# A change to a kernel

A Trainium2 kernel in Tile. Each change is traced through the code before it is run; then its result is given, and at the end why.

## The inputs

From the reference program:

~~~python
D_MODEL = 2048
BATCH = 1
SEQ = 512
DEPTH = 2
DEC_BATCH = 8
DEC_SEQ = 1
PAST_LEN = 2048
PAGE_SIZE = 128
ATT_WIDTH = D_MODEL // 2
RWKV_WIDTH = D_MODEL - ATT_WIDTH
HEAD_DIM = 64
N_Q_HEADS = ATT_WIDTH // HEAD_DIM
N_KV_HEADS = 4
GQA_GROUP = N_Q_HEADS // N_KV_HEADS
KV_WIDTH = N_KV_HEADS * HEAD_DIM
WINDOW = 128
BLOCK = WINDOW
ROT_DIM = HEAD_DIM // 4
ROPE_THETA = 500000.0
RW_HEAD = 64
RW_HEADS = RWKV_WIDTH // RW_HEAD
DECAY_LORA = 64
ICLR_LORA = 64
NORM_EPS = 1e-5
GN_EPS = 64e-5
NEG_BIG = -1e30
Q_OFF = 0
KA_OFF = Q_OFF + ATT_WIDTH
VA_OFF = KA_OFF + KV_WIDTH
R_OFF = VA_OFF + KV_WIDTH
KR_OFF = R_OFF + RWKV_WIDTH
VR_OFF = KR_OFF + RWKV_WIDTH
WD_OFF = VR_OFF + RWKV_WIDTH
AD_OFF = WD_OFF + DECAY_LORA
GA_OFF = AD_OFF + ICLR_LORA
GR_OFF = GA_OFF + ATT_WIDTH
IN_WIDTH = GR_OFF + RWKV_WIDTH
SHIFT_DIM = GA_OFF - R_OFF
kernel_name = "hymba_swa_sink_rwkv7_adaln_step"
_drawn_inputs = setup_inputs
def setup_inputs(seed: int = 0) -> dict:
    key = jax.random.key(seed)
    ks = jax.random.split(key, 25)
    f32 = jnp.float32
    def nrm(k, shape, s):
        return jax.random.normal(k, shape, f32) * s
    return {
        "x_prompt": nrm(ks[0], (BATCH, SEQ, D_MODEL), 1.0),
        "x_sample": nrm(ks[1], (DEC_BATCH, DEC_SEQ, D_MODEL), 1.0),
        "cache_k": nrm(ks[2], (DEPTH, DEC_BATCH, WINDOW, N_KV_HEADS, HEAD_DIM), 1.0),
        "cache_v": nrm(ks[3], (DEPTH, DEC_BATCH, WINDOW, N_KV_HEADS, HEAD_DIM), 1.0),
        "state_wkv": nrm(ks[4], (DEPTH, DEC_BATCH, RW_HEADS, RW_HEAD, RW_HEAD), 1.0),
        "state_shift": nrm(ks[5], (DEPTH, DEC_BATCH, SHIFT_DIM), 1.0),
        "c_prompt": nrm(ks[6], (BATCH, D_MODEL), 1.0),
        "c_sample": nrm(ks[7], (DEC_BATCH, D_MODEL), 1.0),
        "norm_g": 1.0 + nrm(ks[8], (DEPTH, D_MODEL), 0.01),
        "w_ada": nrm(ks[9], (DEPTH, D_MODEL, 3 * D_MODEL), 0.5 * D_MODEL ** -0.5),
        "b_ada": nrm(ks[10], (DEPTH, 3 * D_MODEL), 0.01),
        "w_in": nrm(ks[11], (DEPTH, D_MODEL, IN_WIDTH), D_MODEL ** -0.5),
        "mu_shift": jax.random.uniform(ks[12], (DEPTH, SHIFT_DIM), f32),
        "w0": nrm(ks[13], (DEPTH, RWKV_WIDTH), 0.5),
        "w_decay": nrm(ks[14], (DEPTH, DECAY_LORA, RWKV_WIDTH), 0.1),
        "a0": nrm(ks[15], (DEPTH, RWKV_WIDTH), 0.1),
        "w_iclr": nrm(ks[16], (DEPTH, ICLR_LORA, RWKV_WIDTH), 0.1),
        "k_k": 1.0 + nrm(ks[17], (DEPTH, RWKV_WIDTH), 0.1),
        "k_a": 1.0 + nrm(ks[18], (DEPTH, RWKV_WIDTH), 0.1),
        "r_k": nrm(ks[19], (DEPTH, RW_HEADS, RW_HEAD), 0.1),
        "ln_w": 1.0 + nrm(ks[20], (DEPTH, RWKV_WIDTH), 0.1),
        "ln_b": nrm(ks[21], (DEPTH, RWKV_WIDTH), 0.01),
        "sinks": nrm(ks[22], (DEPTH, N_Q_HEADS), 0.5),
        "w_out": nrm(ks[23], (DEPTH, D_MODEL, D_MODEL), D_MODEL ** -0.5),
        "final_g": 1.0 + nrm(ks[24], (D_MODEL,), 0.01),
    }
def setup_inputs(seed=0):
    import zlib
    import numpy as np
    out = dict(_drawn_inputs(seed))
    spreads = {}
    factors = {'norm_g': 4.019, 'ln_w': 2.931, 'ln_b': 21.444, 'sinks': 30.631, 'final_g': 31.186}
    for name, (base, spread) in spreads.items():
        noise = np.random.default_rng([zlib.crc32(name.encode()), seed]).standard_normal(out[name].shape)
        drawn = base * np.exp(spread * noise) if base else spread * noise
        out[name] = __import__('jax').numpy.asarray(drawn.astype(out[name].dtype))
    for name, factor in factors.items():
        out[name] = (out[name] * factor).astype(out[name].dtype)
    return out
~~~

## The kernel

This version passes the check below. Parts that the changes do not touch are left out, as marked.

~~~python
from contextlib import ExitStack
import numpy as np
import concourse.bass as bass
import concourse.tile as tile
from concourse import mybir
from concourse._compat import with_exitstack
F32 = mybir.dt.float32
F32R = mybir.dt.float32r
AF = mybir.ActivationFunctionType
ALU = mybir.AluOpType
AX = mybir.AxisListType
PSUM = bass.MemoryType.PSUM
DRAM = bass.MemoryType.DRAM
L = 2
D = 2048
KT = 16
T = 512
B = 8
N = T + B
NH = N // 2
SHT = 25
EPS = 1e-5
GN_EPS = 64e-5
NW2 = 68
RAWS = 4
DEC = float(np.exp(-0.5))
T_LORA = 0
T_R, T_KR, T_VR = 1, 2, 3
T_K = 25
T_V = 27
T_Q = 29
T_GR = 37
T_GA = 45
NT = 53
P_MU = 0
P_KK = 25
P_KA = 33
P_RK = 41
P_W0 = 49
P_A0 = 57
P_LNW = 65
P_LNB = 73
P_NG = 81
P_BADA = 97
P_SINK = 145
P_SINKS = 161
NP = 162
C_ID = 0
C_WM = 128
C_AM = 256
C_SEL = 512
C_ID64 = 640
C_ZM = 704
C_RST = 712
C_RC = C_RST + N
C_RS = C_RC + N
C_IDX = C_RS + N
NC = C_IDX + 256
C_BONES = NC
C_CMAT = NC + 128
C_ROT = NC + 256
KO = [8, 9, 10, 11, 12, 13, 14, 15, 0, 1, 2, 3, 4, 5, 6, 7]
EARLY = 3
RF = 4
RELOAD = 4
QA = 5
QS = [(P, m) for P in range(2) for m in range(4)]
def _order():
    o = [("L",)] + [("P", 0, i) for i in range(3)] + [("R", p) for p in range(RF)]
    between = [("R", p) for p in range(RF, 8)] + [("A", i) for i in range(EARLY)]
    for p in range(1, 8):
        o += [("P", p, i) for i in range(3)] + between[p - 1:p]
    o += between[7:]
    o += [("K", 0), ("V", 0), ("K", 1), ("V", 1)]
    for i, q in enumerate(QS):
        o.append(("Q",) + q)
        if i == QA:
            o.append(("A", EARLY))
    o += [("A", i) for i in range(EARLY + 1, 8)]
    return o
ORDER = _order()
SIDE = 1
DIST = 8
SEQ = 14
ELT = 4
LOG = 30
INV = 95
DEPTH = 3
RMS = 24
HQ = 4
LEAD0 = 3
GROUP = 2
HT = 3
PY = (2, 5)
AHEAD = 14
PN = (2,)
ADDED = 20
NR = 4
GATEGAP = 11
ADAGAP = 40
ADQ = 3
FIRST = 7
LEAD = 4
LEADGAP = 8
W = [0, 0, 8, 8, 12, 12, 12, 24, 8, 12, 4, 16, 4, 4, 30, 4, 4, 4, 4, 4, 4, 4, 8, 8, 8, 6, 24, 24, 95, 8, 4, 4, 14, 14, 14, 12, 12, 16, 30, 8, 12, 12, 4, 20, 12, 30, 8, 30, 8, 12, 4, 8, 20, 8, 12, 12, 12, 4, 8, 30, 24, 8, 12, 12, 8, 8, 8, 4, 16, 8, 30, 4, 12, 7, 4, 8, 12, 6, 12, 6]
class Side:
    def __init__(self):
        self.active = []
        self.count = 0
        self.last = 0
    def add(self, gen):
        self.active.append([self.count, gen])
        return self.active[-1]
    def run(self, item):
        try:
            w = next(item[1])
        except StopIteration:
            self.active.remove(item)
            return
        item[0] = self.count + (w or DIST)
    def tick(self):
        self.count += 1
        if self.count - self.last < SIDE or not self.active:
            return
        item = min(self.active, key=lambda x: x[0])
        if item[0] <= self.count:
            self.last = self.count
            self.run(item)
    def drain(self, until=None):
        while self.active and not (until and until()):
            item = min(self.active, key=lambda x: x[0])
            self.count = max(self.count, item[0])
            self.run(item)
@with_exitstack
def body(ctx, tc, xt, ct, consts, pars, wada, win, wout, lora, sst, swkv, ck, cv, cvn, fing,
         o_y, o_kp, o_vp, o_sp, o_sh, o_ks, o_vs, o_vn, o_ss):
    nc = tc.nc
    ve, se, ge, pe, sy = nc.vector, nc.scalar, nc.gpsimd, nc.tensor, nc.sync
    cpool = ctx.enter_context(tc.tile_pool(name="const", bufs=1))
    wp = ctx.enter_context(tc.tile_pool(name="wp", bufs=4))
    lay = ctx.enter_context(tc.tile_pool(name="lay", bufs=1))
    wk = ctx.enter_context(tc.tile_pool(name="wk", bufs=1))
    sm = ctx.enter_context(tc.tile_pool(name="sm", bufs=4))
    accp = ctx.enter_context(tc.tile_pool(name="accp", bufs=2, space=PSUM))
    psp = ctx.enter_context(tc.tile_pool(name="psp", bufs=4, space=PSUM))
    dp = ctx.enter_context(tc.tile_pool(name="dp", bufs=2, space=DRAM))
    ctx.enter_context(tc.manual_schedule())
    side = Side()
    def t2(shape, name, dt=F32):
        return wk.tile(shape, dt, tag="t2", name=name, bufs=NW2)
    def ps1(name):
        return psp.tile([128, 512], F32, tag="ps", name=name)
    def v2(ap):
        return ap.rearrange("p (a b) -> p a b", a=2)
    cs = t2([128, KT * 32], "cs")
    sy.dma_start(out=cs.rearrange("p (k r) -> p k r", r=32), in_=ct)
    cst = cpool.tile([128, NC], F32, name="cst")
    par = cpool.tile([128, L, NP], F32, name="par")
    fg = cpool.tile([128, KT], F32, name="fg")
    sy.dma_start(out=cst[:, 0:128], in_=consts[:, 0:128])
    sy.dma_start(out=par, in_=pars.rearrange("l p c -> p l c"))
    x0 = []
    for k in range(KT):
        x = t2([128, N], "x")
        sy.dma_start(out=x, in_=xt[:, k])
        x0.append(x)
    xs0 = lay.tile([128, KT, B], F32, tag="xs", name="xs", bufs=1)
    one = cpool.tile([128, 1], F32, name="one")
    ve.memset(one, 1.0)
    ident = cst[:, C_ID:C_ID + 128]
    wmask = cst[:, C_WM:C_WM + 128]
    amask = cst[:, C_AM:C_AM + 256]
    selm = cst[:, C_SEL:C_SEL + 128]
    id64 = cst[:, C_ID64:C_ID64 + 64]
    zmask = cst[:, C_ZM:C_ZM + 8].rearrange("p (a m) -> p a m", a=2)
    rst = cst[:, C_RST:C_RST + N]
    rc = cst[:, C_RC:C_RC + N]
    rs = cst[:, C_RS:C_RS + N]
    idx = cst[:, C_IDX:C_IDX + 256].rearrange("p (j t) -> p j t", j=8)
    cT = cpool.tile([128, KT, 32], F32, name="cT")
    ch = t2([128, KT * 32], "ch")
    se.activation(out=ch, in_=cs, func=AF.Tanh, scale=0.5)
    ve.scalar_tensor_tensor(out=ch, in0=ch, scalar=1.0, in1=cs, op0=ALU.add, op1=ALU.mult)
    ve.tensor_scalar(out=cT, in0=ch.rearrange("p (k r) -> p k r", r=32), scalar1=0.5, scalar2=None,
                     op0=ALU.mult)
    hsel = cpool.tile([128, 2], F32, name="hsel")
    sel = cpool.tile([128, 3, 128], F32R, name="sel")
    bones, cmat, rotm = sel[:, 0], sel[:, 1], sel[:, 2]
    bia = cpool.tile([128, 1], F32, name="bia")
    ve.memset(bia, 64 * GN_EPS)
    mhalf = cpool.tile([128, 8], F32, name="mhalf")
    ve.memset(mhalf, -0.5)
    omu = cpool.tile([128, L, SHT], F32, name="omu")
    hwa = cpool.tile([128, L, 16], F32, name="hwa")
    hka = cpool.tile([128, L, 8], F32, name="hka")
    oka = cpool.tile([128, L, 8], F32, name="oka")
    lnw8 = cpool.tile([128, L, 8], F32, name="lnw8")
    nsk = cpool.tile([128, L, 17], F32, name="nsk")
    def derive(mats):
        ve.tensor_copy(hsel, mats[:, 0, 0:128:64])
        ve.tensor_copy(sel, mats)
        ve.tensor_scalar(out=omu, in0=par[:, :, P_MU:P_MU + SHT], scalar1=-1.0, scalar2=1.0,
                         op0=ALU.mult, op1=ALU.add)
        ve.tensor_scalar(out=hwa, in0=par[:, :, P_W0:P_W0 + 16], scalar1=0.5, scalar2=None, op0=ALU.mult)
        ve.tensor_scalar(out=hka, in0=par[:, :, P_KA:P_KA + 8], scalar1=0.5, scalar2=None, op0=ALU.mult)
        ve.tensor_scalar(out=oka, in0=hka, scalar1=-1.0, scalar2=1.0, op0=ALU.mult, op1=ALU.add)
        ve.tensor_scalar(out=lnw8, in0=par[:, :, P_LNW:P_LNW + 8], scalar1=8.0, scalar2=None, op0=ALU.mult)
        ve.tensor_scalar(out=nsk, in0=par[:, :, P_SINK:P_SINK + 17], scalar1=-1.0, scalar2=None, op0=ALU.mult)
    mbd = [[cpool.tile([128, 128], F32, name=f"mbd{i}{j}") for j in range(2)] for i in range(2)]
    for i in range(2):
        for j in range(2):
            ge.memset(mbd[i][j], 0.0)
    mods = [lay.tile([128, 3, KT, 9], F32, tag="mod", name=f"mod{l}", bufs=2) for l in range(L)]
    x1 = dp.tile([128, KT, N], F32, tag="x1", name="x1", bufs=1)
    yd = dp.tile([L, 128, 8, N], F32, tag="yd", name="yd", bufs=1)
    gd = dp.tile([L, 128, KT, N], F32, tag="gd", name="gd", bufs=1)
    def ada(l, blocks, w, ahead, gap):
        mod = mods[l]
        jobs = [(n, k) for n in blocks for k in range(KT)]
        raws = {}
        def load(i):
            if i < len(jobs):
                n, k = jobs[i]
                raws[i] = [t2([128, 512], "rawa") for _ in range(w // 128)]
                for j, raw in enumerate(raws[i]):
                    c = 4 * w * n + 512 * j
                    sy.dma_start(out=raw, in_=wada[l, k * 128:(k + 1) * 128, c:c + 512])
        for i in range(ahead):
            load(i)
        yield gap
        for i, (n, k) in enumerate(jobs):
            if k == 0:
                ap = ps1("adps")
            raw = raws.pop(i)
            for g in range(4):
                pe.matmul(ap[32 * g:32 * g + 32, 0:w], cT[:, k, :],
                          raw[g] if w == 512 else raw[0][:, 128 * g:128 * g + 128],
                          start=(k == 0), stop=(k == KT - 1))
            load(i + ahead)
            if k < KT - 1:
                yield gap
                continue
            asb = t2([128, 512], "asb")
            se.copy(out=asb[:, 0:w], in_=ap[:, 0:w])
            yield W[2]
            q = n * w // 512
            tp = ps1("adT")
            for j in range(w // 128):
                pe.transpose(tp[:, 128 * j:128 * j + 128], asb[:, 128 * j:128 * j + 128], ident)
            for j in range(w // 128):
                ts = slice(j, 16, 4) if w == 512 else slice(4 * (n % 4), 4 * (n % 4) + 4)
                m = mod[:, q, ts]
                bada = par[:, l, P_BADA + 16 * q:P_BADA + 16 * q + 16]
                ve.tensor_tensor(
                    out=m, in0=tp[:, 128 * j:128 * j + 128].rearrange("p (g r) -> p g r", r=32)[:, :, 0:9],
                    in1=bada[:, ts].unsqueeze(2).to_broadcast([128, 4, 9]), op=ALU.add)
                if q == 1:
                    ve.tensor_scalar(out=m, in0=m, scalar1=1.0, scalar2=None, op0=ALU.add)
                    ve.tensor_tensor(out=m, in0=m, in1=par[:, l, P_NG:P_NG + 16][:, ts].unsqueeze(2)
                                     .to_broadcast([128, 4, 9]), op=ALU.mult)
            yield W[3]
    number = {"L": lambda: T_LORA, "P": lambda p, i: 1 + 3 * p + i, "K": lambda i: T_K + i, "V": lambda i: T_V + i,
              "Q": lambda P, m: T_Q + 4 * P + m, "R": lambda i: T_GR + i, "A": lambda i: T_GA + i}
    tiles = [number[it[0]](*it[1:]) for it in ORDER]
    wsrc = [src for l in range(L) for src in [win[l, t] for t in tiles] + [wout[l, t] for t in range(KT)]]
    wseq = []
    for b, n in ((0, FIRST), (NT + KT, 2)):
        wseq += [(b + i, q) for q in range(4) for i in range(n)]
        wseq += [(b + i, q) for i in range(n, NT + KT) for q in range(4)]
        wseq += [(b + i, q, 1) for i in range(NT + KT - HT, NT + KT) for q in range(4)]
    held = [(NT + KT + i, q) for q in range(HQ) for i in range(2)]
    raws, his, splits = {}, {}, {}
    def load_w(n):
        if n < len(wseq):
            i, q = wseq[n][:2]
            raws[n] = wp.tile([128, 4, 128], F32, tag="raw", name="raw", bufs=RAWS)
            sy.dma_start(out=raws[n], in_=wsrc[i][:, 4 * q:4 * q + 4, :])
    def head_w(n):
        if n < len(wseq):
            if wseq[n] in held:
                his[n] = t2([128, 512], "whi", F32R).rearrange("p (k c) -> p k c", k=4)
            else:
                his[n] = wp.tile([128, 4, 128], F32R, tag="hi", name="hi", bufs=DEPTH + 1)
            se.copy(out=his[n], in_=raws[n])
    def split_w(n):
        if n < len(wseq):
            hi = his.pop(n)
            head_w(n + 1)
            if wseq[n] in held:
                lo = t2([128, 512], "wlo", F32R).rearrange("p (k c) -> p k c", k=4)
            else:
                lo = wp.tile([128, 4, 128], F32R, tag="lo", name="lo", bufs=DEPTH)
            ve.tensor_tensor(out=lo, in0=raws.pop(n), in1=hi, op=ALU.subtract)
            splits[wseq[n]] = (n, hi, lo)
            load_w(n + RAWS)
    def acc_tile(name):
        return accp.tile([128, 2, 512], F32, tag="acc", name=name)
# ... lines 298 to 311 left out
    def gemm(i, hh, hl, name):
        ps = acc_tile(name)
        for q in range(4):
            quarter(ps, (i, q), hh, hl)
        return ps[:, :, 0:NH]
    def part(i, q, hh, hl, sums):
        ps = acc_tile("psS")
        quarter(ps, (i, q), hh, hl, 4 * q, 4 * q + 4)
        if q == 0:
            sums[i] = t2([128, N], "part")
            se.copy(out=v2(sums[i]), in_=ps[:, :, 0:NH])
        else:
            ve.tensor_tensor(out=v2(sums[i]), in0=v2(sums[i]), in1=ps[:, :, 0:NH], op=ALU.add)
    def high(x):
        a = t2([128, N], "xhi", F32R)
        se.copy(out=a, in_=x)
        return a
    def low(x, a):
        b = t2([128, N], "xlo", F32R)
        ve.tensor_tensor(out=b, in0=x, in1=a, op=ALU.subtract)
        return a, b
    def sums(lhsT, ab, h, name):
        p = ps1(name)
        for i in range(2):
            pe.matmul(p[:, 0:NH], lhsT, ab[i][:, h * NH:(h + 1) * NH], start=(i == 0), stop=(i == 1))
        return p[:, 0:NH]
    def sumsq(k, x, acc):
        sq = t2([128, N], "sq")
        se.activation(out=sq, in_=x, func=AF.Square)
        if k == 0:
            ve.tensor_copy(acc, sq)
        else:
            ve.tensor_tensor(out=acc, in0=acc, in1=sq, op=ALU.add)
    def rms(acc, h, rstd):
        c0 = h * NH
        ps = ps1("rms")
        for n in range(2):
            pe.matmul(ps[:, n:n + 1], acc[:, c0 + 128 * n:c0 + 128 * n + 128], one, start=True, stop=True)
        pe.matmul(ps[0:NR, 2:3], acc[:, c0 + 256:c0 + NH], one, start=True, stop=True)
        v = sm.tile([128, 4], F32, tag="rmsv", name="rmsv", bufs=2)
        ve.memset(v, 1.0)
# ... lines 353 to 355 left out
        r = sm.tile([128, 4], F32, tag="rmsr", name="rmsr", bufs=2)
# ... lines 357 to 368 left out
    def norm(l, rstd, xb, xs, ks, hh, hl, done, c0=0, c1=T):
# ... lines 370 to 378 left out
        def scaled(k):
            xns[k] = t2([128, T], "xn")
            o, x, m = xns[k][:, c0:c1], xb[k][:, c0:c1], mod[:, 1, k, 0:1]
            if k % 4 in PN:
                ge.tensor_tensor(out=o, in0=x, in1=rstd[:, c0:c1], op=ALU.mult)
                ge.tensor_scalar(out=o, in0=o, scalar1=m, scalar2=None, op0=ALU.mult)
            else:
                ve.scalar_tensor_tensor(out=o, in0=x, scalar=m, in1=rstd[:, c0:c1], op0=ALU.mult, op1=ALU.mult)
# ... lines 387 to 404 left out
    def layer(l, hh, hl, xprev, xnext, start, prepare, after):
        mod = mods[l]
        base = l * (NT + KT)
        sstl = lay.tile([128, SHT, B], F32, tag="sst", name="sstl", bufs=1)
        sy.dma_start(out=sstl, in_=sst[l])
        stash = lay.tile([128, SHT, 9], F32, tag="stash", name="stash", bufs=1)
        dw = lay.tile([128, N], F32R, tag="dw", name="dw")
        da = lay.tile([128, N], F32R, tag="da", name="da")
        ysa = lay.tile([128, 8, B], F32, tag="ysa", name="ysa")
        gsa = lay.tile([128, 8, B], F32, tag="gsa", name="gsa")
        yb = {}
        yo = {}
        def shifted(ps, j, m):
            prev = t2([128, 528], "prev")
            ve.memset(prev[:, 0:1], 0.0)
            se.copy(out=v2(prev[:, 1:N + 1]), in_=ps)
            ve.tensor_copy(stash[:, j, :], ps[:, 1, NH - 9:NH])
            se.activation(out=v2(m), in_=ps, func=AF.Identity, scale=omu[:, l, j:j + 1])
            yield W[4]
            ve.tensor_copy(prev[:, T:N], sstl[:, j, :])
            ve.scalar_tensor_tensor(out=m, in0=prev[:, 0:N], scalar=par[:, l, P_MU + j:P_MU + j + 1], in1=m,
                                    op0=ALU.mult, op1=ALU.add)
        def lora_in(ps):
            dm = t2([128, N], "dm")
            yield from shifted(ps, 24, dm)
            yield W[5]
            se.activation(out=dm[0:64], in_=dm[0:64], func=AF.Tanh)
            se.copy(out=dw[0:64], in_=dm[0:64])
            se.copy(out=da[64:128], in_=dm[64:128])
            yield W[6]
            ve.tensor_tensor(out=dw[64:128], in0=dm[0:64], in1=dw[0:64], op=ALU.subtract)
            ve.tensor_tensor(out=da[0:64], in0=dm[64:128], in1=da[64:128], op=ALU.subtract)
        def chain(p, lw, r, kr, v):
            pc = lambda c: par[:, l, c + p:c + p + 1]
            yield W[7]
            smp = sm.tile([128, 6, B], F32, tag="smp", name="smp", bufs=3)
            rbd = sm.tile([128, B, 2], F32, tag="rbd", name="rbd", bufs=2)
# ... lines 442 to 460 left out
            rns = low(rn, rnh)
            ve.tensor_scalar(out=sg, in0=sg, scalar1=1.0, scalar2=None, op0=ALU.add)
            pi = sg
            ve.tensor_tensor_scan(out=pi, data0=rst, data1=sg, initial=0.0, op0=ALU.mult, op1=ALU.add)
            yield W[11]
            rn2 = rn
            for h in range(2):
                pp = sums(bones, rns, h, "kkn")
                ve.tensor_scalar(out=rn2[:, h * NH:(h + 1) * NH], in0=pp, scalar1=1e-24, scalar2=None,
                                 op0=ALU.max)
                yield W[12]
# ... lines 472 to 478 left out
            pend8 = sm.tile([128, 8], F32, tag="pend", name="pend", bufs=3)
# ... lines 480 to 520 left out
            d1 = dp.tile([2, 16, 32, 32], F32, tag="d1", name="d1")
# ... lines 522 to 543 left out
            f = wk.tile([128, 32, 32], F32, tag="inv", name="f", bufs=1)
            for j in range(4):
                ge.dma_start(out=f[j:128:4], in_=d1.rearrange("b c s t -> (b c) s t"))
            xi = wk.tile([128, 8, 32], F32, tag="xi", name="xi", bufs=1)
            ge.tensor_copy(xi, idx)
            tmp = wk.tile([128, 8, 31], F32, tag="invt", name="tmp", bufs=1)
            kbt = []
            sv = []
            for s in range(31):
# ... lines 553 to 564 left out
                if s == 5:
                    ps = ps1("vsT")
                    pe.transpose(ps[0:B, 0:128], smp[:, 4], ident)
                    vrow = sm.tile([B, 128], F32, tag="vrow", name="vrow", bufs=2)
                    se.copy(out=vrow, in_=ps[0:B, 0:128])
                    d3 = dp.tile([B, 128], F32, tag="d3", name="d3")
# ... lines 571 to 582 left out
            d2 = dp.tile([2, 16, 32, 32], F32, tag="d2", name="d2")
# ... lines 584 to 595 left out
            for h in range(2):
                x1s.append(sm.tile([128, 8, 32], F32, tag="x1", name="x1", bufs=2))
# ... lines 598 to 613 left out
            for c in range(8):
# ... lines 615 to 631 left out
                rr = sm.tile([128, 128], F32, tag="rr", name="rr", bufs=2)
                ve.tensor_copy(rr[64:128], rp)
                yield W[32]
                if c:
                    mp = sm.tile([128, 128], F32, tag="mp", name="mp", bufs=2)
# ... lines 637 to 650 left out
                for h in range(2):
# ... lines 652 to 655 left out
                    else:
                        ve.tensor_scalar(out=m1[hs, hs], in0=mn[hs], scalar1=pend8[hs, c:c + 1],
                                         scalar2=None, op0=ALU.mult)
                se.copy(out=y[:, 64 * c:64 * c + 64], in_=yp)
                yield W[34]
# ... lines 661 to 736 left out
        def keys(P, ps):
# ... lines 738 to 740 left out
            kS[P] = lay.tile([128, B], F32, tag=f"ks{P}", name="ks")
# ... lines 742 to 753 left out
        def values(P, ps):
# ... lines 755 to 758 left out
            vs = lay.tile([128, B], F32, tag=f"vs{P}", name="vs")
# ... lines 760 to 768 left out
        def attend(P, m, ps):
# ... lines 770 to 792 left out
            for n0 in range(0, 4, 2):
                s = []
                mx = sm.tile([128, 2, 4], F32, tag="mx", name="mx", bufs=4)
                es = sm.tile([128, 2, 4], F32, tag="es", name="es", bufs=4)
                for u in range(2):
# ... lines 798 to 812 left out
                    yield W[53]
                ve.tensor_scalar(out=mx[:, :, 0:2], in0=mx[:, :, 0:2], scalar1=-1.0, scalar2=None, op0=ALU.mult)
                ve.tensor_tensor(out=es[:, :, 0:2], in0=mx[:, :, 0:2],
                                 in1=nsk[:, l, col:col + 2].unsqueeze(2).to_broadcast([128, 2, 2]), op=ALU.subtract)
# ... lines 817 to 825 left out
                for i in range(2):
                    s0 = 128 if n0 + i == 0 else 0
                    for u in range(2):
                        ve.tensor_scalar(out=s[u][:, i, s0:256], in0=s[u][:, i, s0:256],
                                         scalar1=es[:, u, 2 + i:3 + i], scalar2=None, op0=ALU.mult)
                yield W[55]
                ptbs = []
# ... lines 833 to 856 left out
            yb[k] = ya
            if k < EARLY:
                gr = t2([128, N], "gr")
                sy.dma_start(out=gr, in_=gd[l, :, k])
# ... lines 861 to 866 left out
        def attend_samples():
            sy.dma_start(out=o_vs[l], in_=cvn[l, :, 1:128, :])
            pn = sm.tile([128, B], F32, tag="pn", name="pn", bufs=1)
            osb = sm.tile([128, 2, B, 4], F32, tag="osb", name="osb", bufs=1)
            osp = sm.tile([128, 2, B, 4], F32, tag="osp", name="osp", bufs=1)
            kc, vc = {}, {}
            def load(b):
                if b < B:
                    kc[b] = t2([128, 2, 132], "ktc")
                    sy.dma_start(out=kc[b][:, :, 0:128], in_=ck[l, :, :, b, :])
                    vc[b] = t2([128, 256], "vc")
                    sy.dma_start(out=vc[b], in_=cv[l, :, b, :])
            load(0)
            yield W[60]
            for b in range(B):
# ... lines 882 to 893 left out
                st4 = sm.tile([128, 4], F32, tag="st4", name="st4", bufs=4)
# ... lines 895 to 903 left out
                ve.reciprocal(out=st4[:, 3:4], in_=st4[:, 1:2])
                ve.tensor_scalar(out=s[:, 0:129], in0=s[:, 0:129], scalar1=st4[:, 3:4], scalar2=None,
                                 op0=ALU.mult)
                ve.tensor_copy(pn[:, b:b + 1], s[:, 128:129])
# ... lines 908 to 916 left out
                    pe.matmul(po[64 * u:64 * u + 64, 4 * P:4 * P + 4], vc[b][:, 64 * kv:64 * kv + 64],
                              ptb[:, 32 * kv:32 * kv + 4], start=True, stop=True)
                ve.tensor_copy(osp[:, :, b, :], po[:, 0:8].rearrange("p (a m) -> p a m", a=2))
            z = sm.tile([128, 2, B, 4], F32, tag="z", name="z", bufs=1)
            ve.tensor_tensor(out=z, in0=pn.unsqueeze(1).unsqueeze(3).to_broadcast([128, 2, B, 4]),
                             in1=zmask.unsqueeze(2).to_broadcast([128, 2, B, 4]), op=ALU.mult)
            yield W[65]
            bp = ps1("pnb")
            pe.matmul(bp[:, 0:64], selm, z.rearrange("p a b m -> p (a b m)"), start=True, stop=True)
            bv = bp[:, 0:64].rearrange("p (a b m) -> p a b m", a=2, b=B)
            for P in range(2):
                ve.tensor_tensor(out=osb[:, P], in0=bv[:, P], in1=vT[P].unsqueeze(2).to_broadcast([128, B, 4]),
                                 op=ALU.mult)
                ve.tensor_tensor(out=ysa[:, 4 * P:4 * P + 4].rearrange("p m b -> p b m"), in0=osb[:, P],
                                 in1=osp[:, P], op=ALU.add)
            yield from gate_samples()
        def split_samples(k):
            a, b = yo[k]
            ve.tensor_tensor(out=ysa[:, k], in0=ysa[:, k], in1=gsa[:, k], op=ALU.mult)
            se.copy(out=a[:, T:N], in_=ysa[:, k])
            ve.tensor_tensor(out=b[:, T:N], in0=ysa[:, k], in1=a[:, T:N], op=ALU.subtract)
        def split_y(k, y):
            a = t2([128, N], "yh", F32R)
            b = t2([128, N], "yl", F32R)
            w = N if k >= 8 else T
            se.copy(out=a[:, 0:w], in_=y[:, 0:w])
            yield W[66]
            ve.tensor_tensor(out=b[:, 0:w], in0=y[:, 0:w], in1=a[:, 0:w], op=ALU.subtract)
            yo[k] = (a, b)
            if k < 8 and done_s:
                split_samples(k)
        def gate_samples():
            done_s.append(1)
            for k in [k for k in range(8) if k in yo]:
                split_samples(k)
                yield W[67]
        def gate(k, ps):
            th = t2([128, N], "th")
            se.activation(out=v2(th), in_=ps, func=AF.Tanh, scale=0.5)
            yield W[68]
            ve.scalar_tensor_tensor(out=v2(th), in0=v2(th), scalar=1.0, in1=ps, op0=ALU.add, op1=ALU.mult)
            if k < 8:
                ve.tensor_scalar(out=gsa[:, k], in0=th[:, T:N], scalar1=0.5, scalar2=None, op0=ALU.mult)
            if k in yb:
                yield from gated(k, th)
            else:
                sy.dma_start(out=gd[l, :, k], in_=th)
        def gated(k, th):
            ve.scalar_tensor_tensor(out=th[:, 0:T], in0=yb.pop(k), scalar=0.5, in1=th[:, 0:T], op0=ALU.mult,
                                    op1=ALU.mult)
            yield W[69]
            yield from split_y(k, th)
        def reload():
            for k in range(8, KT):
                y = t2([128, N], "yre")
                sy.dma_start(out=y, in_=yd[l, :, k - 8])
                yield W[70]
                yield from split_y(k, y)
                yield W[71]
        def now(gen):
            side.run(side.add(gen))
        pr = {}
        for t, it in enumerate(ORDER):
            kind, i = it[0], it[1:]
            ps = start(t) if t < (2 if l else FIRST) else gemm(base + t, hh, hl, "ps" + kind)
            if kind == "L":
                now(lora_in(ps))
            elif kind == "P":
                pr[i] = t2([128, N], ("r", "kr", "v")[i[1]])
                now(shifted(ps, 8 * i[1] + i[0], pr[i]))
                if i[1] == 0:
                    lw = sm.tile([128, 2, 128], F32, tag="lw", name="lw", bufs=1)
                    sy.dma_start(out=lw, in_=lora[l, :, :, 128 * i[0]:128 * i[0] + 128])
                if i[1] == 2:
                    side.add(chain(i[0], lw, *(pr.pop((i[0], j)) for j in range(3))))
            elif kind == "K":
                side.add(keys(i[0], ps))
            elif kind == "V":
                side.add(values(i[0], ps))
            elif kind == "Q":
                if i == QS[ADQ]:
                    side.add(ada(l, range(8, 12), 128, 2, GATEGAP))
                side.add(attend(*i, ps))
            elif kind == "R":
                now(gate(8 + i[0], ps))
            elif kind == "A":
                if i[0] >= EARLY:
                    side.drain(lambda: i[0] in yb)
                if i[0] == RELOAD:
                    side.drain(lambda: len(done_q) == 8 and len(done_r) == 8)
                    side.add(reload())
                now(gate(i[0], ps))
        sy.dma_start(out=o_sh[l], in_=stash)
        side.drain(lambda: done_s and len(yo) == KT)
        def modulation():
            yield from ada(l + 1, range(2), 512, 2, ADAGAP)
            modulated.append(l + 1)
        if l + 1 < L:
            side.add(modulation())
        acc = lay.tile([128, N], F32, tag="ssq", name="acc", bufs=1)
        xs = lay.tile([128, KT, B], F32, tag="xs", name="xsn", bufs=1)
        yh, yl = [yo[k][0] for k in KO], [yo[k][1] for k in KO]
        xb, xo = [], {}
        added = [0, 0]
        def begin(m):
            xo[m] = t2([128, N], "xo")
            sy.dma_start(out=xo[m], in_=xprev[:, m])
            xb.append(t2([128, N], "xnew"))
        def residual(m, ps, h):
            xn = xb[m]
            c0, c1 = h * NH, NH + h * (T - NH)
            ve.scalar_tensor_tensor(out=xn[:, c0:c1], in0=ps[:, h, 0:c1 - c0], scalar=mod[:, 2, m, 0:1],
                                    in1=xo[m][:, c0:c1], op0=ALU.mult, op1=ALU.add)
            if h:
                ve.tensor_tensor(out=xs[:, m], in0=ps[:, 1, T - NH:NH], in1=mod[:, 2, m, 1:9], op=ALU.mult)
                ve.tensor_tensor(out=xs[:, m], in0=xs[:, m], in1=xo[m][:, T:N], op=ALU.add)
        def finish(m, halves):
            xn = xb[m]
            if halves[-1]:
                ve.tensor_copy(xn[:, T:N], xs[:, m])
                if xnext is not None:
                    sy.dma_start(out=xnext[:, m], in_=xn)
            cols = slice(halves[0] * NH, (halves[-1] + 1) * NH)
            sq = t2([128, N], "sq")
            se.activation(out=sq[:, cols], in_=xn[:, cols], func=AF.Square)
            yield W[72] if m < KT - 1 else 2
            if m:
                ve.tensor_tensor(out=acc[:, cols], in0=acc[:, cols], in1=sq[:, cols], op=ALU.add)
            else:
                ve.tensor_copy(acc, sq)
            for h in halves:
                added[h] += 1
            prepare(m, halves, xn)
        def then(h):
            while added[h] < KT:
                yield 1
            yield ADDED
            yield from after(h, acc, xb, xs)
        for m in range(KT - HT):
            begin(m)
            ps = gemm(base + NT + m, yh, yl, "psO")
            for h in range(2):
                residual(m, ps, h)
            now(finish(m, (0, 1)))
        for h in range(2):
            for m in range(KT - HT, KT):
                if not h:
                    begin(m)
                ps = acc_tile("psO")
                for q in range(4):
                    quarter(ps, (base + NT + m, q) + (1,) * h, yh, yl, halves=(h,))
                residual(m, ps, h)
                now(finish(m, (h,)))
            side.add(then(h))
    first = ada(0, [n for q in range(4) for n in (q, 4 + q)], 128, AHEAD, 0)
    next(first)
    acc = lay.tile([128, N], F32, tag="ssq", name="acc0", bufs=1)
    hh, hl, sums0 = [], [], {}
    def channels(q):
        for i in range(2 * (KT + 1)):
            next(first)
            if q == 0 or i % GROUP == GROUP - 1:
                yield LEADGAP
        yield from norm(0, rstd, x0, xs0, range(4 * q, 4 * q + 4), hh, hl, [])
    def stream():
        for q in range(4):
            yield from channels(q)
    lead = stream()
    for k in range(KT):
        sumsq(k, x0[k], acc)
    for _ in range(LEAD0):
        next(lead)
    rstd = t2([128, N], "rstd")
    roots = [rms(acc, h, rstd) for h in range(2)]
    for g in roots + roots:
        next(g)
    for _ in range(KT + 1 - LEAD0):
        next(lead)
    sy.dma_start(out=xs0, in_=xt[:, :, T:N])
    for n in range(RAWS):
        load_w(n)
    for _ in range(KT):
        next(lead)
    head_w(0)
    split_w(0)
    while not hh:
        next(lead)
    for n in range(1, DEPTH):
        split_w(n)
    while len(hh) < 4:
        next(lead)
    for _ in range(LEAD):
        next(lead)
    side.add(lead)
    for q in range(3):
        for i in range(FIRST):
            if (q, i) == (2, 1):
                mats = t2([128, 3, 128], "mats")
                sy.dma_start(out=mats, in_=consts[:, NC:NC + 384].rearrange("p (i c) -> p i c", i=3))
                sy.dma_start(out=cst[:, 128:NC], in_=consts[:, 128:NC])
                sy.dma_start(out=fg, in_=fing)
            if (q, i) == (2, FIRST - 1):
                derive(mats)
            part(i, q, hh, hl, sums0)
        side.drain(lambda: len(hh) >= 4 * q + 8)
    def start0(t):
        part(t, 3, hh, hl, sums0)
        return v2(sums0.pop(t))
    def after0(h, acc, xb, xs):
        if not h:
            rstd1.append(t2([128, N], "rstd"))
        yield from rms(acc, h, rstd1[0])
        while not modulated:
            yield 1
        yield from norm(1, rstd1[0], xb, xs, range(4 * HQ), hh1, hl1, done[h], h * NH, NH + h * (T - NH))
        if h and HQ < 4:
            yield from norm(1, rstd1[0], xb, xs, range(4 * HQ, KT), hh1, hl1, done[2])
    hh1, hl1, rstd1, modulated, done = [], [], [], [], [[], [], []]
    layer(0, hh, hl, xt, x1, start0, lambda m, halves, xn: None, after0)
    started = [acc_tile("psS"), acc_tile("psS")]
    for h, q in [(h, q) for h in range(2) for q in range(HQ)] + [(2, q) for q in range(HQ, 4)]:
        side.drain(lambda: len(done[h]) >= 4 * (q - HQ * (h == 2)) + 4)
        for i in range(2):
            quarter(started[i], (NT + KT + i, q), hh1, hl1, halves=(0, 1) if h == 2 else (h,))
    def prepare1(m, halves, xn):
        for h in halves:
            if m % 2 == 0:
                out[h].append(t2([128, 2, NH], "yo"))
            ge.tensor_scalar(out=out[h][m // 2][:, m % 2], in0=xn[:, h * NH:h * NH + NH], scalar1=fg[:, m:m + 1],
                             scalar2=None, op0=ALU.mult)
    def after1(h, acc, xb, xs):
        rstd = t2([128, N], "rstd")
        yield from rms(acc, h, rstd)
        for k in range(0, KT, 2):
            o = out[h][k // 2]
            eng = ge if h and k // 2 in PY else ve
            eng.tensor_tensor(out=o, in0=o, in1=rstd[:, h * NH:h * NH + NH].unsqueeze(1).to_broadcast([128, 2, NH]),
                              op=ALU.mult)
            sy.dma_start(out=o_y[:, k:k + 2, h * NH:h * NH + NH], in_=o)
            yield 8
    out = [[], []]
    layer(1, hh1, hl1, x1, None, lambda t: started[t][:, :, 0:NH], prepare1, after1)
    side.drain()
def _q_heads():
    return [[8 * P + 4 * u + m for u in range(2)] for P in range(2) for m in range(4)]
def _columns():
    r = np.arange
    cols = [r(4608, 4736)]
    for p in range(8):
        cols += [o + 128 * p + r(128) for o in (1536, 2560, 3584)]
    cols += [1024 + r(128), 1152 + r(128), 1280 + r(128), 1408 + r(128)]
    heads = [np.concatenate([64 * h + r(64) for h in hs]) for hs in _q_heads()]
    cols += heads
    cols += [5760 + 128 * p + r(128) for p in range(8)]
    cols += [4736 + h for h in heads]
    rows = heads + [1024 + 128 * p + r(128) for p in range(8)]
    return np.concatenate(cols), np.concatenate([rows[k] for k in KO])
def _constants():
    f = np.float32
    c = np.zeros((128, NC + 384), f)
    p = np.arange(128)
    c[:, C_ID:C_ID + 128] = np.eye(128)
    blk = (p[:, None] // 64 == p[None] // 64).astype(f)
    c[:, C_BONES:C_BONES + 128] = blk
    c[:, C_CMAT:C_CMAT + 128] = np.eye(128) - blk / 64
    rot = np.zeros((128, 128), f)
    for u in range(2):
        for i in range(8):
            rot[64 * u + 8 + i, 64 * u + i] = -1.0
            rot[64 * u + i, 64 * u + 8 + i] = 1.0
    c[:, C_ROT:C_ROT + 128] = rot
    s, t = np.arange(64)[:, None], np.arange(64)[None]
    c[0:64, C_WM:C_WM + 64] = s <= t
    c[64:128, C_WM:C_WM + 64] = s <= t
    c[0:64, C_WM + 64:C_WM + 128] = s < t
    c[64:128, C_WM + 64:C_WM + 128] = s < t
    kj = np.arange(256)[None]
    rel = 128 + p[:, None] - kj
    c[:, C_AM:C_AM + 256] = np.where((rel >= 0) & (rel <= 128), 0.0, -1e30)
    c[:, C_SEL:C_SEL + 128] = (p[:, None] // 32) % 2 == p[None] // 64
    c[:, C_ID64:C_ID64 + 64] = p[:, None] % 64 == np.arange(64)[None]
    zm = np.zeros((128, 2, 4), f)
    for kv in range(4):
        for m in range(4):
            zm[32 * kv + m, kv // 2, m] = 1.0
    c[:, C_ZM:C_ZM + 8] = zm.reshape(128, 8)
    rst = np.ones(N, f)
    rst[0:T:64] = 0.0
    rst[T:] = 0.0
    c[:, C_RST:C_RST + N] = rst
    inv = np.power(f(500000.0), -np.arange(8, dtype=f) * f(2.0 / 16)).astype(f)
    pos = np.concatenate([np.arange(T), np.full(B, 2048)]).astype(f)
    ang = (pos[None] * inv[:, None]).astype(f)
    cos, sin = np.cos(ang).astype(f), np.sin(ang).astype(f)
    rc, rs = np.ones((128, N), f), np.zeros((128, N), f)
    for u in range(2):
        for x in range(2):
            rc[64 * u + 8 * x:64 * u + 8 * x + 8] = cos
            rs[64 * u + 8 * x:64 * u + 8 * x + 8] = sin
    c[:, C_RC:C_RC + N] = rc
    c[:, C_RS:C_RS + N] = rs
    c[:, C_IDX:NC] = np.tile(np.eye(32).reshape(4, 256), (32, 1))
    return c
def _arrays(i):
    a = {k: np.asarray(v) for k, v in i.items()}
    tr = lambda x, *ax: np.ascontiguousarray(np.transpose(x, ax))
    cols, rows = _columns()
    x = np.concatenate([a["x_prompt"][0], a["x_sample"][:, 0]])
    c = np.zeros((32, D), a["c_prompt"].dtype)
    c[0:1], c[1:9] = a["c_prompt"], a["c_sample"]
    chan = lambda v, n: v.reshape(L, n, 128).transpose(0, 2, 1)
    heads = np.array(_q_heads()).reshape(-1)
    sk = a["sinks"]
    sks = np.zeros((L, 128, 1), sk.dtype)
    for kv in range(4):
        sks[:, 32 * kv:32 * kv + 4, 0] = sk[:, 4 * kv:4 * kv + 4]
    mu = a["mu_shift"]
    pars = np.concatenate([
        chan(mu, SHT), chan(a["k_k"], 8), chan(a["k_a"], 8), chan(a["r_k"].reshape(L, 1024), 8),
        chan(a["w0"], 8), chan(a["a0"], 8), chan(a["ln_w"], 8), chan(a["ln_b"], 8), chan(a["norm_g"], 16),
        chan(a["b_ada"], 48), np.broadcast_to(sk[:, None, heads], (L, 128, 16)), sks], axis=2)
    sst = a["state_shift"]
    return {
        "xt": tr(x.reshape(N, KT, 128), 2, 1, 0),
        "ct": tr(c.reshape(32, KT, 128), 2, 1, 0),
        "consts": _constants(),
        "pars": np.ascontiguousarray(pars),
        "wada": np.ascontiguousarray(a["w_ada"]),
        "win": tr(a["w_in"][:, :, cols].reshape(L, KT, 128, NT, 128), 0, 3, 2, 1, 4),
        "wout": tr(a["w_out"][:, rows].reshape(L, KT, 128, KT, 128), 0, 3, 2, 1, 4),
        "lora": np.stack([np.concatenate([a[k]] * 2, axis=1) for k in ("w_decay", "w_iclr")], axis=2),
        "sst": tr(sst.reshape(L, B, SHT, 128), 0, 3, 2, 1),
        "swkv": tr(a["state_wkv"].reshape(L, B, 8, 2, 64, 64), 0, 2, 3, 5, 1, 4).reshape(L, 8, 128, B, 64),
        "ck": tr(a["cache_k"].reshape(L, B, 128, 2, 2, 64), 0, 4, 5, 3, 1, 2).reshape(L, 128, 2, B, 128),
        "cv": tr(a["cache_v"].reshape(L, B, 128, 256), 0, 2, 1, 3),
        "cvn": np.ascontiguousarray(a["cache_v"].reshape(L, B, 128, 256)),
        "fing": tr(a["final_g"].reshape(KT, 128), 1, 0),
    }
_OUTS = [
    ("y", (128, KT, N)),
    ("kp", (L, 128, 2, 128)),
    ("vp", (L, 128, 2, 128)),
    ("sp", (L, 8, 128, 64)),
    ("sh", (L, 128, SHT, 9)),
    ("ks", (L, 128, 2, B, 128)),
    ("vs", (L, B, 127, 256)),
    ("vn", (L, 128, 2, B)),
    ("ss", (L, 8, 128, B, 64)),
]
def _results(r):
    tr = lambda x, *ax: np.ascontiguousarray(np.transpose(x, ax))
    y = tr(r["y"], 2, 1, 0).reshape(N, D)
    cache = lambda x: tr(x.reshape(L, 2, 64, 2, 128), 0, 4, 3, 1, 2).reshape(L, 1, 128, 4, 64)
    sp = tr(r["sp"].reshape(L, 8, 2, 64, 64), 0, 1, 2, 4, 3).reshape(L, 1, 16, 64, 64)
    sh = tr(r["sh"], 0, 3, 2, 1).reshape(L, 9, SHT * 128)
    ks = tr(r["ks"].reshape(L, 2, 64, 2, B, 128), 0, 4, 5, 3, 1, 2).reshape(L, B, 128, 4, 64)
    vn = tr(r["vn"].reshape(L, 2, 64, 2, B), 0, 4, 3, 1, 2).reshape(L, B, 1, 256)
    vs = np.concatenate([r["vs"], vn], axis=2).reshape(L, B, 128, 4, 64)
    ss = tr(r["ss"].reshape(L, 8, 2, 64, B, 64), 0, 4, 1, 2, 5, 3).reshape(L, B, 16, 64, 64)
    return (y[None, 0:T], y[T:, None], cache(r["kp"]), cache(r["vp"]), sp, sh[:, 0:1], ks, vs, ss, sh[:, 1:9])
def kernel(**inputs):
    import concourse.bacc as _bacc
    import concourse.tile as _tile
    from concourse import mybir as _mybir
    from concourse.bass_utils import run_bass_kernel_spmd as _run
    nc = _bacc.Bacc("TRN2", target_bir_lowering=False, num_devices=1)
    arrays, args = {}, []
    for name, a in _arrays(inputs).items():
        arrays[f"in_{name}_dram"] = a
        args.append(nc.dram_tensor(f"in_{name}_dram", a.shape, _mybir.dt.from_np(a.dtype), kind="ExternalInput").ap())
    for name, shape in _OUTS:
        args.append(nc.dram_tensor(f"out_{name}_dram", shape, F32, kind="ExternalOutput").ap())
    with _tile.TileContext(nc) as tc:
        body(tc, *args)
    r = _run(nc, [arrays], core_ids=[0])
    return _results({name: r.results[0][f"out_{name}_dram"] for name, _ in _OUTS})
~~~

## The check

Each version is built for the chip and then run in the instruction-level simulator with its race detector on. The run must end, and the outputs must be finite and agree with the reference within bounds. A version can fail by a data race, a semaphore race, a deadlock, NaN or inf, wrong values, a read of memory that it has not written, or a refusal by the build. The simulator fills memory that was never written with NaN and refuses most reads of bytes that still belong to an earlier tile. Tile gives a tile its slot at its first write; tiles of one tag take their slots in the order in which the code first writes them, while other ready work may be reordered; a deadlock over slots is found when the kernel is built. The race detector takes semaphore waits and drains, with what follows from them, as order. Queue order serves between TensorE's matmuls and transposes, except in the row-tile case below; on another engine it does not order a compute instruction's write after an earlier compute instruction's read, whatever the distance. It also counts as data races, when nothing orders them, two engines on one PSUM bank and 32-partition quadrant, reads included; two matmuls from different row tiles of one tiling mode into one bank and quadrant; and two Pool instructions in which different Q7 cores both read or both write the same 16 partitions, the cores being counted from each operand's start partition. A wait on an engine's compute instruction covers its earlier compute instructions. Most reads of SBUF or PSUM bytes last written under another tensor's name are refused, padding included.

## Change 1, to the kernel above

~~~diff
--- before.py
+++ after.py
@@ -21,7 +21,7 @@
 SHT = 25
 EPS = 1e-5
 GN_EPS = 64e-5
-NW2 = 68
+NW2 = 90
 RAWS = 4
 DEC = float(np.exp(-0.5))
 T_LORA = 0
@@ -49,9 +49,8 @@
 C_WM = 128
 C_AM = 256
 C_SEL = 512
-C_ID64 = 640
-C_ZM = 704
-C_RST = 712
+C_ZM = 640
+C_RST = 648
 C_RC = C_RST + N
 C_RS = C_RC + N
 C_IDX = C_RS + N
@@ -60,7 +59,7 @@
 C_CMAT = NC + 128
 C_ROT = NC + 256
 KO = [8, 9, 10, 11, 12, 13, 14, 15, 0, 1, 2, 3, 4, 5, 6, 7]
-EARLY = 3
+EARLY = 2
 RF = 4
 RELOAD = 4
 QA = 5
@@ -171,7 +170,6 @@
     wmask = cst[:, C_WM:C_WM + 128]
     amask = cst[:, C_AM:C_AM + 256]
     selm = cst[:, C_SEL:C_SEL + 128]
-    id64 = cst[:, C_ID64:C_ID64 + 64]
     zmask = cst[:, C_ZM:C_ZM + 8].rearrange("p (a m) -> p a m", a=2)
     rst = cst[:, C_RST:C_RST + N]
     rc = cst[:, C_RC:C_RC + N]
@@ -1013,7 +1011,7 @@
             modulated.append(l + 1)
         if l + 1 < L:
             side.add(modulation())
-        acc = lay.tile([128, N], F32, tag="ssq", name="acc", bufs=1)
+        acc = t2([128, N], "acc")
         xs = lay.tile([128, KT, B], F32, tag="xs", name="xsn", bufs=1)
         yh, yl = [yo[k][0] for k in KO], [yo[k][1] for k in KO]
         xb, xo = [], {}
@@ -1070,7 +1068,7 @@
             side.add(then(h))
     first = ada(0, [n for q in range(4) for n in (q, 4 + q)], 128, AHEAD, 0)
     next(first)
-    acc = lay.tile([128, N], F32, tag="ssq", name="acc0", bufs=1)
+    acc = t2([128, N], "acc")
     hh, hl, sums0 = [], [], {}
     def channels(q):
         for i in range(2 * (KT + 1)):
@@ -1194,7 +1192,6 @@
     rel = 128 + p[:, None] - kj
     c[:, C_AM:C_AM + 256] = np.where((rel >= 0) & (rel <= 128), 0.0, -1e30)
     c[:, C_SEL:C_SEL + 128] = (p[:, None] // 32) % 2 == p[None] // 64
-    c[:, C_ID64:C_ID64 + 64] = p[:, None] % 64 == np.arange(64)[None]
     zm = np.zeros((128, 2, 4), f)
     for kv in range(4):
         for m in range(4):
~~~

### Trace

1. The diff, hunk by hunk.
   - `NW2` 68 → 90: the slot count of tag `t2` in pool `wk` (SBUF).
   - `C_ID64` is dropped. `C_ZM` becomes 640 and `C_RST` 648, and every later column (`C_RC`, `C_RS`, `C_IDX`, `NC`, `C_BONES`, `C_CMAT`, `C_ROT`) moves down 64.
   - `EARLY` 3 → 2: the order of the gate tiles and the `k < EARLY` branch of `attend`.
   - The `id64` view is removed.
   - `acc` in `layer` moves from `lay` tag `ssq` (bufs=1) to tag `t2`.
   - `acc` for layer 0's input norm moves the same way.
   - The `id64` fill in `_constants` is removed.
   - No PSUM bank, semaphore or DRAM shape changes, except the width of `consts`.

2. Constants. `N` = 520, so `C_RST` = 648, `C_RC` = 1168, `C_RS` = 1688, `C_IDX` = 2208, `NC` = 2464. `zmask` takes 640 to 648, exactly up to `rst`. `_constants` fills with `c[:, C_ZM:C_ZM + 8]`, `C_RST:C_RST + N` and `C_IDX:NC` (256 columns), from the same names. The loads are `consts[:, 0:128]`, then `consts[:, 128:NC]` into `cst[:, 128:NC]`, and `consts[:, NC:NC + 384]` into `mats`. All widths agree, and `cst` is `[128, NC]`. Is `id64` read anywhere? No printed line reads it after its definition; the left-out lines are unseen.

3. `EARLY` = 2. `_order` gives `between` = four `R` items (RF = 4 to 7) plus `A` 0 and 1, six entries. The loop over p = 1..7 takes `between[0:1]` to `between[6:7]`; the last slice is empty, and so is `between[7:]`. The `A` tiles are therefore 0 and 1 early, `("A", 2)` after `QA` = 5, then 3 to 7: eight in all. With 1 + 24 + 8 + 4 + 8 + 8 the list has 53 entries, equal to `NT`. `tiles` and `wsrc` follow from `ORDER`, so weights and consumers stay paired.

4. Is a gate's value read before it is stored? For k = 0 and 1, `gate` runs before `yb[k]` exists, so it takes `sy.dma_start(out=gd[l, :, k], in_=th)`, and `attend` reads `gd[l, :, k]` under `k < EARLY`. For k = 2, `if i[0] >= EARLY: side.drain(lambda: i[0] in yb)` makes `yb[2]` exist before `gate` runs, so it goes through `gated`. `QS[2]` has been issued by then, since `QA` = 5. The bookkeeping holds; the tail of `attend` is partly left out.

5. `acc` in `t2`. At kernel start it is first written by `sumsq(0, ...)` through `ve.tensor_copy(acc, sq)`, all 520 columns. In `layer`, `finish(0, (0, 1))` copies all of `sq`, whose `cols` is 0:520 for `halves` (0, 1). Both are written before `rms` reads them. A rotating tag could matter if `acc` held a slot for long, but 22 slots are added against one extra long-lived tile. The remaining question is whether those 22 slots exist in memory.

6. Slot size of `t2`. The largest tile with the tag is `prev`, `[128, 528]` fp32, 2112 B per partition, a multiple of 32. Tiles of `[128, N]` take 2080 B. Slots of one tag take the size of the largest tile, so 68 slots took 143616 B and 90 take 190080 B. Growth is 46464 B; `id64` returns 256 B and `ssq` 2080 B, a net growth of 44128 B. That is not small, so the sum is formed.

7. Sum per partition after the change, each tile rounded up to 32 B.
   - `const`: `cst` 9856, `par` 1312, `fg` 64, `one` 32, `cT` 2048, `hsel` 32, `sel` 1536, `bia` 32, `mhalf` 32, `omu` 224, `hwa` 128, `hka`, `oka` and `lnw8` 192, `nsk` 160, four `mbd` 2048. Total 17696.
   - `wp`: `raw` 4 × 2048, `hi` 4 × 2048, `lo` 3 × 2048. Total 22528.
   - `lay`, printed tiles only: `xs` 512, `mod` 2 × 1728, `sst` 800, `stash` 928, `dw` and `da` 4160, `ysa` and `gsa` 512, `ks`/`vs` 128. Total 10496.
   - `wk`: `t2` 190080, `inv` 4096, `xi` 1024, `invt` 992. Total 196192.
   - `sm`, printed tiles only: `smp` 576, `rbd` 128, `pend` 96, `vrow` 1024, `x1` 2048, `rr` 1024, `mp` 1024, `mx` and `es` 256, `pn` 32, `osb` and `osp` 512, `st4` 128, `z` 256, `lw` 1024, `rmsv` and `rmsr` 128. Total 8256.
   - Sum: 255168 B.

8. The limit. The Trainium skill's SBUF page gives 224 KiB active per partition on trn2 (229376 B), about 208 KiB (212992 B) after the descriptor scratch. The sum is over the usable size by about 42,300 B and over the physical size by 25792 B. Left-out lines could only add to it. As a check of the method, the version before gives 255168 − 44128 = 211040 B, which is about 1,800 B under the usable size of about 208 KiB and consistent with a kernel that builds.

9. Can the pools share space? `const`, `wp`, `lay`, `wk` and `sm` are all entered through `ctx.enter_context` on `body`'s exit stack, so all five are open together to the end. `t2` plus `const` plus `wp` alone come to 230304 B, already past 229376.

10. Weighing. The reordering, the renumbered constants and the moved `acc` all close on printed lines. The space overflow does not depend on schedule or data, and it is met while the kernel is built, before any simulated instruction. The forecast is that the build will refuse the kernel for lack of SBUF space.

Verdict before the run: the build refuses it (chance of passing: 2 in 100).

### Result

The version was refused by the build.

~~~text
ValueError: Not enough space for pool "wk" with 191.59375 kb per partition, max_allocated=0 in MemoryType.SB. There was 158.3125 kb per partition left
  Pool allocated at kernel.py:141
  line 1287, in kernel: body(tc, *args)
~~~

## Trying a fix

Step 7 found it: its 196192 B for `wk` is the message's 191.59375 kb, from `NW2 = 90`. The 158.3125 kb left must also hold `sm`, opened later. At 2112 B per slot, 69 fits and 70 cannot, given step 7's 8256 B for `sm`.

~~~diff
--- before.py
+++ after.py
@@ -22,5 +22,5 @@
 EPS = 1e-5
 GN_EPS = 64e-5
-NW2 = 90
+NW2 = 69
 RAWS = 4
 DEC = float(np.exp(-0.5))
~~~

With 69 slots `wk` takes 151840 B of the 162112 B left, leaving 10272 B for `sm`. The kernel before left `sm` at most 10048 B and built, so `sm` fits. The one slot gained pays for `acc`. A slot deadlock remains possible, because `EARLY` = 2 moves the gate tiles and keeps `yb[2]` until its gate; `yo` then holds one pair fewer after the queries, so that risk looks modest. Chance of passing: 83 in 100.

The patched version passed the check.

The run confirms that 69 slots fit and that no slot deadlock or race arises with `EARLY` = 2 and `acc` in `t2`; the patched version was not run on a chip. The patch removes the overflow that the build refused. It gives up 21 of the 22 added slots. No run tested whether `acc` needs the one that is left.

## Why change 1 failed

The rule is that pools open together must fit together in a partition. Their lifetimes come from the one exit stack in `body`, the usable size of about 208 KiB from the Trainium skill's SBUF page, and the refusal from the build. Before the change `NW2 = 68` kept `wk` small enough for that. The `EARLY` line alters the order of the gate tiles and frees no pool space.

On a chip. The build refuses this version, so no program exists and nothing reaches a chip.

The trace in hindsight. Steps 6 to 9 decided it, and their sums hold when recounted. From 208 KiB the message implies 50880 B already taken, against 50720 in step 7 for `const`, `wp` and `lay`; the 160 B are likely in left-out lines or allocator detail. They do not change the verdict, but with step 7's 8256 B for `sm` they are what keeps a 70th slot from fitting, and no run tried 70.

Step 2 left reads of `id64` in unseen lines open; the patched version keeps its removal and passes, which settles that. The same run includes the `EARLY = 2` order of steps 3 and 4 and the moved `acc` of step 5, so the part of `attend` that was not printed hid no fault there that the check finds.

To carry over. When a change raises the slot count of a shared tag, multiply the added slots by the largest tile of that tag and add up all pools open at the same time against the usable partition size. Small buffers removed in the same change may return far less than the slots take.
